# A change to a kernel

A Trainium2 kernel in raw Bass. Each change is traced through the code before it is run; then its result is given, and at the end why.

## The inputs

From the reference program:

~~~python
D_MODEL = 1024
BATCH = 1
SEQ = 512
DEPTH = 2
HEAD_DIM = 64
A_Q_HEADS = 8
A_KV_HEADS = 2
WINDOW = 128
ROPE_DIM = HEAD_DIM // 4
ROPE_THETA = 500000.0
B_HEADS = 4
B_DK = 64
B_DV = 64
C_HEADS = 4
C_DK = 64
C_DV = 64
CONV_WIDTH = 4
CHUNK = 64
D_FF = -(-8 * D_MODEL // (3 * 256)) * 256
D_MIX = A_Q_HEADS * HEAD_DIM + B_HEADS * B_DV + C_HEADS * C_DV
C_CONV_CH = C_HEADS * (2 * C_DK + C_DV)
IN_SIZES = (A_Q_HEADS * HEAD_DIM, A_KV_HEADS * HEAD_DIM, A_KV_HEADS * HEAD_DIM,
            B_HEADS * B_DK, B_HEADS * B_DK, B_HEADS * B_DV, B_HEADS * B_DV,
            C_CONV_CH, C_HEADS * C_DV, C_HEADS, C_HEADS)
D_IN = sum(IN_SIZES)
NORM_EPS = 1e-6
SSD_EXPAND = 2
SSD_INNER = SSD_EXPAND * D_MODEL
SSD_HEAD_DIM = 64
SSD_HEADS = SSD_INNER // SSD_HEAD_DIM
SSD_GROUPS = 4
SSD_STATE = 128
SSD_CONV = 5
SSD_CHUNK = 128
SSD_CONV_CH = SSD_INNER + 2 * SSD_GROUPS * SSD_STATE
DIFF_HEAD_DIM = 64
DIFF_HEADS = D_MODEL // (2 * DIFF_HEAD_DIM)
Q_BLOCK = 128
def setup_inputs(seed=0):
    out = dict(first_inputs(seed))
    for name, value in second_inputs(seed + 1).items():
        if name != "x":
            out[name + "_2"] = value
    return out
def setup_inputs(seed=0):
    import zlib
    import numpy as np
    out = dict(_drawn_inputs(seed))
    spreads = {}
    factors = {'attn_q_norm': 8.0,
     'attn_k_norm': 8.0,
     'attn_sinks': 8.0,
     'hgrn_out_norm': 6.538,
     'gdn_out_norm': 8.0,
     'norm_ffn': 2.742,
     'mem_2': 6.445,
     'conv_b_2': 64.0,
     'd_skip_2': 200.0,
     'ssd_norm_w_2': 200.0,
     'diff_lam_2': 8.0,
     'diff_norm_w_2': 64.0,
     'w_mem_kv_2': 6.172,
     'w_br_cross_2': 6.148,
     'gate_b_2': 8.0,
     'ln_g_2': 3.986,
     'ln_b_2': 3.894}
    for name, (base, spread) in spreads.items():
        noise = np.random.default_rng([zlib.crc32(name.encode()), seed]).standard_normal(out[name].shape)
        drawn = base * np.exp(spread * noise) if base else spread * noise
        out[name] = __import__('jax').numpy.asarray(drawn.astype(out[name].dtype))
    for name, factor in factors.items():
        out[name] = (out[name] * factor).astype(out[name].dtype)
    return out
~~~

## The kernel

This version passes the check below. Parts that the changes do not touch are left out, as marked.

~~~python
import math
from contextlib import ExitStack
import concourse.bass as bass
from concourse import mybir
F32 = mybir.dt.float32
F32R = mybir.dt.float32r
I32 = mybir.dt.int32
ALU = mybir.AluOpType
ACT = mybir.ActivationFunctionType
AX = mybir.AxisListType.X
D = 1024
S = 512
FF = 2816
# ... lines 14 to 35 left out
class Sem:
    def __init__(self, handle):
        self.handle, self.n = handle, 0
    def up(self, by=1):
        self.n += by
        return self.handle, by
# ... lines 42 to 47 left out
    def then_inc(self, sem, by):
        return self
# ... lines 50 to 56 left out
class Engine:
    def __init__(self, name, e, done):
        self.name, self.e, self.done, self.known = name, e, done, {}
        self.t = 0.0
    def wait_ge(self, *marks):
        for mark in marks:
            if mark is not None and self.known.get(mark[0], 0) < mark[1]:
                self.e.wait_ge(mark[0].handle, mark[1])
                self.known[mark[0]] = mark[1]
    def now(self):
        return (self.done, self.done.n) if self.done.n else None
    def own(self):
        if self.done.n:
            self.wait_ge((self.done, self.done.n))
class Tensor(Engine):
    def mm(self, o, pairs):
        for i, (l, r) in enumerate(pairs):
            stop = i == len(pairs) - 1
            ins = self.e.matmul(o, l, r, start=i == 0, stop=stop)
            self.t += max(width(r) / 596, 0.21)
        ins.then_inc(*self.done.up())
        return self.now()
    def add(self, o, l, r, stop=False):
        self.e.matmul(o, l, r, start=False, stop=stop).then_inc(*self.done.up())
        self.t += 0.21
        return self.now()
    def tr(self, o, i, ident):
        self.e.transpose(o, i, ident).then_inc(*self.done.up())
        self.t += 0.11
        return self.now()
class Vector(Engine):
    def tt(self, o, a, b, op, par=False):
        if not par:
            self.own()
        self.e.tensor_tensor(o, a, b, op).then_inc(*self.done.up())
        return self.now()
    def ts(self, o, a, s1, s2, op0, op1=None, par=False):
        if not par:
            self.own()
        if op1 is None:
            self.e.tensor_scalar(o, a, s1, None, op0).then_inc(*self.done.up())
        else:
            self.e.tensor_scalar(o, a, s1, s2, op0, op1).then_inc(*self.done.up())
        return self.now()
    def stt(self, o, a, s1, b, op0, op1, par=False):
        if not par:
            self.own()
        self.e.scalar_tensor_tensor(out=o, in0=a, scalar=s1, in1=b, op0=op0, op1=op1).then_inc(*self.done.up())
        return self.now()
    def red(self, o, a, op, par=False):
        if not par:
            self.own()
        self.e.tensor_reduce(o, a, AX, op).then_inc(*self.done.up())
        return self.now()
    def rec(self, o, a, par=False):
        if not par:
            self.own()
        self.e.reciprocal(o, a).then_inc(*self.done.up())
        return self.now()
    def cp(self, o, a, par=False):
        if not par:
            self.own()
        self.e.tensor_copy(o, a).then_inc(*self.done.up())
        return self.now()
    def zero(self, o):
        self.own()
        self.e.memset(o, 0.0).then_inc(*self.done.up())
        return self.now()
    def fill(self, o, x):
        self.e.memset(o, x).then_inc(*self.done.up())
    def scan(self, o, a, b, par=False):
        if not par:
            self.own()
        self.e.tensor_tensor_scan(o, a, b, 0.0, ALU.mult, ALU.add).then_inc(*self.done.up())
        return self.now()
    def pred(self, o, mask, a):
        self.e.copy_predicated(o, mask, a).then_inc(*self.done.up())
        return self.now()
    def bn_stats(self, o, a):
        self.own()
        self.e.bn_stats(o, a).then_inc(*self.done.up())
        return self.now()
    def bn_aggr(self, o, a):
        self.own()
        self.e.bn_aggr(o, a).then_inc(*self.done.up())
        return self.now()
class Scalar(Engine):
    def act(self, o, a, f, scale=1.0, bias=None, acc=None, par=False):
        if not par:
            self.own()
        kw = dict(scale=scale)
        if bias is not None:
            kw["bias"] = bias
        if acc is not None:
            kw["accum_out"] = acc
        self.e.activation(o, a, f, **kw).then_inc(*self.done.up())
        return self.now()
    def cp(self, o, a, par=False):
        return self.act(o, a, ACT.Copy, par=par)
class Dma(Engine):
    def move(self, sem, out, in_):
        if sem.n:
            self.wait_ge((sem, sem.n))
        self.e.dma_start(out, in_).then_inc(*sem.up(16))
        return (sem, sem.n)
def width(ap):
    n = 1
    for s in ap.shape[1:]:
        n *= s
    return n
# ... lines 167 to 172 left out
    def __init__(self, key, w, n0, nw, kt, x, ev, nt=4, by_token=True, ns=512, ready=(), before=None, after=None,
                 fence=False, ks=KS, m0=0, pool="gemm", cost_ev=(0.7, 0)):
        self.key, self.w, self.n0, self.nw, self.kt, self.x, self.ev = key, w, n0, nw, kt, x, ev
        self.nt, self.by_token, self.ns, self.ready = nt, by_token, ns, ready
        self.before, self.after, self.fence = before or {}, after or {}, fence
        self.cost = 1 if isinstance(x, tuple) else 2
        self.ks, self.m0, self.pool, self.cost_ev = ks, m0, pool, cost_ev
        self.pairs = by_token and nw == 256 and pool == "main"
        self.chunks = [("gemm", self, k0) for k0 in range(0, kt, ks)]
    def tile(self, m):
        return ((self.key, m // 2 * 2), m % 2 * 256) if self.pairs else ((self.key, m), 0)
class Ada:
    def __init__(self, l, nb, scr, last=None):
        self.key, self.l, self.nb, self.scr, self.fence, self.cost = ("ada", l, nb), l, nb, scr, False, 0
        self.ks, self.nw = KS, 512
        self.last = last
        self.chunks = [("ada", self, k0) for k0 in range(0, 8, KS)]
def braid(a, b):
    a, b, out = list(a), list(b), []
    while a or b:
        if a:
            out.append(a.pop(0))
        if b:
            out.append(b.pop(0))
# ... lines 197 to 199 left out
def lookahead(group, warm):
    held = {n: group[n][1].cost for n in range(warm)}
    nxt, out = warm, []
    for n in range(len(group)):
        now, used = [], sum(held.values())
        while nxt < len(group):
# ... lines 206 to 210 left out
            held[nxt] = cost
            used += cost
            now.append(nxt)
            nxt += 1
        held.pop(n)
        out.append(now)
    return out
def program(nc, T, out):
    ctx = ExitStack()
    with ctx:
        def sb(name, shape, dt=F32):
            return ctx.enter_context(nc.sbuf_tensor(name, shape, dt))
        def sem(name):
            s = Sem(ctx.enter_context(nc.semaphore(name)))
            sems.append(s)
            return s
        sems = []
        cst = sb("cst", [128, K_NF])
        X = sb("X", [128, 4, D])
        with nc.sbuf_tensor("HTh", [128, 8, S], F32R) as hh, nc.sbuf_tensor("HTl", [128, 8, S], F32R) as hl:
            HT = (hh, hl)
        HF = sb("HF", [128, 2, 4096])
        SPL = [(sb(f"sph{i}", [128, KS, 512], F32R), sb(f"spl{i}", [128, KS, 512], F32R)) for i in range(NSP)]
        RG = [sb(f"ring{i}", [128, KS, 512]) for i in range(RING)]
        with nc.sbuf_tensor("arena_r", [128, ARENA], F32R) as ARr:
            pass
        AR = sb("arena", [128, ARENA])
        c2 = sb("c2", [128, NC2])
        r2 = sb("r2", [128, NR2])
        c1s = sb("c1", [128, 2, NC1])
        modt = sb("modt", [128, 2, 48])
        r1 = r2[:, 0:NR1]
# ... lines 243 to 249 stand in the diff
        Gd = nc.dram_tensor("gd", (4, 128, 3072), F32, kind="Internal").ap()
        Dg = nc.dram_tensor("dgd", (4, 128, 1024), F32, kind="Internal").ap()
        Cg = nc.dram_tensor("cgd", (4, 128, 1024), F32, kind="Internal").ap()
        GTd = nc.dram_tensor("gtd", (2, 2048), F32, kind="Internal").ap()
        KVd = nc.dram_tensor("kvd", (2, 128, 4096), F32, kind="Internal").ap()
        Xd = nc.dram_tensor("xd", (128, 4, 1024), F32, kind="Internal").ap()
        banks = [ctx.enter_context(nc.psum_tensor(f"ps{i}", [128, 512], F32)) for i in range(8)]
        pe_done, dve_done, act_done, pool_done, sp_done = [sem(n) for n in (
            "pe_done", "dve_done", "act_done", "pool_done", "sp_done")]
        ld = {n: sem(f"ld_{n}") for n in ("cst", "pos", "x", "c", "c1", "nf", "xsave", "xback", "r1", "gtb", "gtrow", "gtrow2",
# ... lines 260 to 266 left out
        at = Marks()
        bank_of, plans, past = {}, {}, set()
# ... lines 269 to 276 left out
        U = cst[:, K_U:K_U + 128]
# ... lines 278 to 283 left out
        def ar(off, *shape, of=None):
# ... lines 285 to 291 left out
            elif len(shape) == 3:
                v = v.rearrange("p (a b c) -> p a b c", a=shape[0], b=shape[1])
            return v
        def take(pe, key, pool="side"):
            i = POOLS[pool][lane[pool] % len(POOLS[pool])]
            lane[pool] += 1
            pe.wait_ge(at["free", held_by[i]] if i in held_by else None)
            held_by[i] = key
            bank_of[key] = banks[i]
            return banks[i]
        def weave(q, phase, main, sides, gates=(), chain=(), turn=1 << 30):
# ... lines 303 to 327 left out
            def can():
                out = []
                for n, _, after, first in sides:
                    if n not in over and all(x in over for x in after):
                        c = first.get(count.get(n, 0), 0) if isinstance(first, dict) else first
                        if all(met(x) for x in (c if isinstance(c, list) else [c])):
                            out.append((due.get(n, 0), n))
# ... lines 335 to 344 left out
            others = [n for n, _, _, _ in sides if n not in chain]
            while "main" not in over:
                if slot >= turn:
# ... lines 348 to 352 left out
                    if who is None:
                        go_on()
                        continue
                    step(who)
                    slot += who == "main"
                    continue
# ... lines 359 to 363 left out
                for _ in range(STEPS):
                    who = pick([(d, n) for d, n in can() if d <= q.t + SLACK])
                    if who is None:
                        break
                    step(who)
            slot = 1 << 30
# ... lines 370 to 376 stand in the diff
                c = dict(kind=kind, b=b, k0=k0, id=len(order))
                if kind == "gemm":
                    c["ws"] = n_split[0]
                    n_split[0] += 1
                    if b.cost == 2:
                        c["xs"] = n_split[0]
                        n_split[0] += 1
                    for k in ("ws", "xs"):
                        if k in c:
                            split_of[c[k]] = len(order)
                order.append(c)
            groups[name] = g
        n_split, split_of = [0], {}
        def view(z, ks, cols):
            if ks == KS:
                return z[:, :, 0:cols]
            return z.rearrange("p a b -> p (a b)").rearrange("p (a b) -> p a b", a=ks)[:, :, 0:cols]
        def ring(c):
            i = c["id"]
# ... lines 396 to 398 left out
            return view(RG[i % RING], c["b"].ks, c["b"].nw)
        def halves_of(n, ks, cols):
            return [view(SPL[n % NSP][j], ks, cols) for j in range(2)]
        def spare(n):
            return at["run", split_of[n - NSP]] if n >= NSP else None
        def x_of(c):
            b = c["b"]
            return b.x[:, c["k0"]:c["k0"] + b.ks, 0:b.ns]
        def act_ready(a, c):
# ... lines 408 to 410 left out
            a.wait_ge(at["ring", c["id"]], spare(c["ws"]))
            hi, _ = halves_of(c["ws"], b.ks, b.nw)
            at["hi", c["id"]] = a.cp(hi, ring(c), par=True)
            if b.cost == 2:
                a.wait_ge(*[at[k] for k in (b.ready(c["k0"]) if callable(b.ready) else b.ready)], spare(c["xs"]))
                hi, _ = halves_of(c["xs"], b.ks, b.ns)
                at["xhi", c["id"]] = a.cp(hi, x_of(c), par=True)
        def dve_ready(v, c):
            b = c["b"]
            if c["kind"] == "ada":
                acc = b.scr[0]
                v.wait_ge(at["ring", c["id"]])
                if c["k0"] == 0:
                    v.wait_ge(at[b.last] if b.last else None)
                for k in range(c["k0"], c["k0"] + KS):
                    w = ring(c)[:, k - c["k0"], :]
                    if k == 0:
                        v.ts(acc, w, cond[:, 0:1], None, ALU.mult)
                    else:
                        v.stt(acc, w, cond[:, k:k + 1], acc, ALU.mult, ALU.add)
                at["ring_read", c["id"]] = v.now()
                if c["k0"] + KS == 8:
                    at["adasum", b.l, b.nb] = v.now()
                return
            hi, lo = halves_of(c["ws"], b.ks, b.nw)
            v.wait_ge(at["hi", c["id"]])
            at["lo", c["id"]] = at["ring_read", c["id"]] = v.tt(lo, ring(c), hi.bitcast(F32), ALU.subtract, par=True)
            if b.cost == 2:
                hi, lo = halves_of(c["xs"], b.ks, b.ns)
                v.wait_ge(at["xhi", c["id"]])
                at["xlo", c["id"]] = v.tt(lo, x_of(c), hi.bitcast(F32), ALU.subtract, par=True)
        READY = dict(act=act_ready, dve=dve_ready)
        def warm_up(q, name, first, end):
            g = groups[name]
            for n in range(first, end):
                READY[q.name](q, order[g["base"] + n])
        def main_pe(pe, name):
            g = groups[name]
            for n in range(len(g["items"])):
                c = order[g["base"] + n]
                b, k0 = c["b"], c["k0"]
                load_d = sum(1.25 * max(order[g["base"] + j]["b"].cost, 1) for j in g["ahead"][n])
                if c["kind"] == "ada":
                    if k0 + KS == 8:
# ... lines 455 to 462 left out
                        at["ada", b.l, b.nb] = pe.now()
                    at["run", c["id"]] = pe.now()
                    yield (load_d, 0)
                    continue
                wh, wl = halves_of(c["ws"], b.ks, b.nw)
                if b.cost == 2:
                    xh, xl = halves_of(c["xs"], b.ks, b.ns)
# ... lines 470 to 475 stand in the diff
                    pe.wait_ge(*[at[k] for k in b.ready(k0)])
# ... lines 477 to 484 stand in the diff
                        pe.wait_ge(at["nfr"])
                        pe.e.matmul(bank[:, :], NFr[0][0:1, :], zero.to_broadcast([1, 512]), start=True, stop=False)
                    i = 0
                    for k in range(b.ks):
                        for w, x in ((wh, xh), (wh, xl), (wl, xh)):
                            l, r = (x[:, k, ms], w[:, k, :]) if b.by_token else (w[:, k, ms], x[:, k, :])
                            ins = pe.e.matmul(o, l, r, start=k0 == 0 and i == 0 and not b.pairs,
                                              stop=k0 + b.ks == b.kt and i == 3 * b.ks - 1 and (c0 > 0 or not b.pairs))
                            i += 1
                            pe.t += max(width(r) / 2260, 0.115)
                    ins.then_inc(*pe.done.up())
                    if k0 + b.ks == b.kt:
                        at[b.key, m] = pe.now()
                    if m == b.nt - 1:
                        at["run", c["id"]] = pe.now()
                    d, a = b.cost_ev if k0 + b.ks == b.kt else (0, 0)
                    yield (load_d * (m == 0) + d, load_d * (m == 0) + a)
        def main_of(q, name):
            g = groups[name]
            for n in range(len(g["items"])):
                c = order[g["base"] + n]
                b, k0 = c["b"], c["k0"]
                if k0 == 0 and c["kind"] == "gemm" and q.name in b.before:
                    b.before[q.name](q)
# ... lines 509 to 515 stand in the diff
                        ADA[q.name](q, b)
                    yield
                    continue
                for m in range(b.nt):
                    if k0 + b.ks == b.kt and q.name in b.ev:
                        bank, c0 = b.tile(m)
                        for mm in (m - 1, m) if c0 else () if b.pairs else (m,):
                            _, cc = b.tile(mm)
                            o = bank_of[bank][:, cc:cc + (b.nw if b.by_token else b.ns)]
                            q.wait_ge(at[b.key, m])
                            freed = b.ev[q.name](q, b.m0 + mm, o)
                        if (c0 or not b.pairs) and freed is not None:
                            at["free", bank] = freed
                    if k0 + b.ks == b.kt and m == b.nt - 1 and q.name in b.after:
# ... lines 530 to 533 left out
        def ada_dve(v, b):
# ... lines 535 to 547 left out
            at["mod", b.l, b.nb] = v.now()
        def ada_pool(p, b):
            row, part = b.scr[1], b.nb // 2
            if part in (2, 5):
                n0 = (part // 3) * 1024 + (b.nb % 2) * 512
                p.wait_ge(at["adasum", b.l, b.nb], (gt_stored, gt_stored.n) if gt_stored.n else None)
                at["gtb", b.l, b.nb] = p.move(ld["gtb"], row, T["gtb"][b.l][n0:n0 + 512].partition_broadcast(128))
                p.wait_ge(at["gtsum", b.l, b.nb])
                at["gt", b.l, part // 3] = p.move(gt_stored, GTd[b.l:b.l + 1, n0:n0 + 512], row[0:1, :])
# ... lines 557 to 559 left out
        def rstd_dve(v, key, buf, scale, eps):
            at[key, "ms"] = v.ts(buf, buf, scale, eps, ALU.mult, ALU.add)
            v.wait_ge(at[key, "root"])
            at[key, "rstd"] = v.rec(buf, buf)
        def rstd_act(a, key, buf):
            a.wait_ge(at[key, "ms"])
# ... lines 566 to 602 left out
        def angles_dve(v, l):
# ... lines 604 to 606 left out
            for which, (n, o, kf) in enumerate(((8, 0, K_F8), (32, 16, K_F32))):
                ang, rn = [sm[:, 120 + 128 * i:120 + 128 * i + 4 * n].rearrange("p (m n) -> p m n", m=4) for i in range(2)]
                v.tt(ang, bc(cst[:, kf:kf + n], 1, 4), bc(pf[:, 4 * which:4 * which + 4], 2, n), ALU.mult)
                for cos in (1, 0):
                    dst = tabs[:, :, o + (0 if cos else n):o + (0 if cos else n) + n]
                    v.ts(rn, ang, 1.0 / TWO_PI, 0.25 * cos, ALU.mult, ALU.add)
                    v.ts(rn, rn, MAGIC, None, ALU.add)
                    v.ts(rn, rn, -MAGIC, None, ALU.add)
# ... lines 615 to 617 left out
                    v.ts(dst, dst, math.pi / 2 * cos, None, ALU.add)
                    at["angles"] = v.ts(dst, dst, 3.1415925, -3.1415925, ALU.min, ALU.max)
                    yield
            yield
        def angles_act(a, l):
            for _ in range(4):
# ... lines 624 to 627 left out
        xn = ar(0, 4, 1024)
        def norm0(q):
# ... lines 630 to 634 left out
            elif q.name == "act":
# ... lines 636 to 641 left out
            elif q.name == "dve":
                yield
                q.wait_ge(at[key, "square", 3])
                rstd_dve(q, key, sm[:, 600:604], 1.0 / D, 1e-6)
                yield
                for m in (0, 2):
                    at[key, "xn", m] = q.ts(xn[:, m, :], X[:, m, :], sm[:, 600 + m:601 + m], None, ALU.mult, par=m > 0)
                at[key, "xn", "half"] = q.now()
                yield
# ... lines 651 to 663 stand in the diff
            j = ar(ARENA - 1024, 1024)
            for m in range(4):
                a.wait_ge(at[marks[m]])
                at[key, "square", m] = a.act(j, X[:, m, :], ACT.Square, acc=sm[:, 600 + m:601 + m])
        def norm_scale(a, key):
            a.wait_ge(at[key, "rstd"])
# ... lines 670 to 679 stand in the diff
        def ht_pe(pe, key, src, marks):
            for k in range(8):
                bank = take(pe, (key, "ht", k))
                pe.wait_ge(*[at[x] for x in marks])
# ... lines 684 to 689 stand in the diff
                    warm_up(a, key, 2, 3)
                f = scr[:, k % 2, :]
                if scale is None:
                    a.wait_ge(at[key, "htt", k])
                    f = bank_of[key, "ht", k][:, :]
                elif k % 2:
                    bank = bank_of[key, "ht", k]
                    a.wait_ge(at[key, "htt", k], at[key, "htl", k - 2] if k > 1 else None)
                    a.wait_ge(*[at[x] for x in marks(k)])
                    t = a.act(f, bank[:, :], ACT.Identity, scale=scale[:, k:k + 1], bias=bias[:, k:k + 1], par=k > 1)
                    at["free", (key, "ht", k)] = t
                    a.wait_ge(t)
                else:
                    a.wait_ge(at[key, "htf", k])
# ... lines 704 to 711 stand in the diff
                elif k % 2 == 0:
                    bank = bank_of[key, "ht", k]
                    v.wait_ge(at[key, "htt", k], at[key, "htl", k - 2] if k > 1 else None)
                    t = v.ts(f, bank[:, :], scale[:, k:k + 1], bias[:, k:k + 1], ALU.mult, ALU.add, par=k > 1)
                    at[key, "htf", k] = at["free", (key, "ht", k)] = t
                v.wait_ge(at[key, "hth", k])
                at[key, "htl", k] = v.tt(HT[1][:, k, :], f, HT[0][:, k, :].bitcast(F32), ALU.subtract, par=True)
                if scale is None:
                    at["free", (key, "ht", k)] = at[key, "htl", k]
# ... lines 721 to 732 left out
        CIN = [X.rearrange("p m a -> p (m a)")[:, 516 * i:516 * i + 516] for i in range(6)]
# ... lines 734 to 739 left out
        def ht_ready(key, ks):
            return lambda k0: [(key, "hth", k0 + ks - 1), (key, "htl", k0 + ks - 1)]
        def mix_blocks(l):
            W = T["w_in"][l]
# ... lines 744 to 847 left out
        def att_dve(v, l):
            v.wait_ge(at["q", l], at["kv", l], at["r1", l], at["tabs"])
# ... lines 850 to 872 left out
            for n in range(10):
                if 0 < n < 9:
                    m, j = UA[n - 1]
                    SC, (mx, su, es) = sc_of(j), small_a(j)
                    _, kw = keys_of(m)
# ... lines 878 to 900 left out
        def att_act(a, l):
# ... lines 902 to 914 left out
            for n in range(10):
# ... lines 916 to 922 left out
                if n < 8:
                    m, j = UA[n]
                    SC, (mx, su, es) = sc_of(j), small_a(j)
                    _, kw = keys_of(m)
# ... lines 927 to 1209 left out
        def finish_dve(v, l, which, m, o, ss, gate):
            v.wait_ge(at[(which, l, m), "root"])
# ... lines 1212 to 1236 left out
        KB, QD, KG = [ar(O_C + 516 + 1024 * i, 4, 256) for i in range(3)]
# ... lines 1238 to 1257 left out
        def gdn_pe(pe, l):
# ... lines 1259 to 1271 left out
            for m in range(4):
                bank = take(pe, ("g5", l, m), "gdn")
                pe.e.matmul(bank.rearrange("p (h t) -> p h t", h=4), NFr[0][:, :], bc(NFr[1][:, :], 1, 4), start=True, stop=False)
                for h in range(4):
                    ins = pe.e.matmul(bank[:, h * 128:(h + 1) * 128], v3(gg)[:, m, h:h + 1].to_broadcast([128, 128]), U,
                                      start=False, stop=h == 3)
                pe.t += 1.1
                ins.then_inc(*pe.done.up())
# ... lines 1280 to 1282 left out
            for m in range(4):
                yield (2.7, 0)
                for half in range(2):
                    bank = take(pe, ("tr", l, m, half), "gdn")
                    pe.wait_ge(at["qkn", l, m])
                    for u in range(4 - 2 * half):
                        src = ((TOK[:, m, 0:256], TOK[:, m, 256:512]), (KB[:, m, :], QD[:, m, :]))[half][u // 2]
# ... lines 1290 to 1380 left out
        def values_pe(pe, l, m):
            bank = take(pe, ("vn", l, m), "vn")
            pe.wait_ge(at["nw", l], at["qt", l])
# ... lines 1384 to 1393 left out
        def gdn_act(a, l):
# ... lines 1395 to 1425 left out
            for m in range(4):
                yield
                for half in range(2):
                    k = 4 - 2 * half
                    a.wait_ge(at["tr_t", l, m, half])
# ... lines 1431 to 1441 left out
        def inv_act(a, l):
# ... lines 1443 to 1450 left out
            for half in range(2):
                a.wait_ge(at["qt_t", l, half])
# ... lines 1453 to 1644 left out
        def residual_pool(p, l, g, gt, marks):
            p.wait_ge(*[at[x] for x in marks], at["gt", l, g])
            at[("res", l, g), "gate"] = p.move(ld["gtrow" if g == 0 else "gtrow2"], gt,
                                               GTd[l, g * 1024:g * 1024 + 1024].partition_broadcast(128))
        def ffn_blocks(l):
            HTR = ht_ready(("ffn", l), KS)
            def gate_act(c0):
                def ev(a, c, p):
                    t = at["hgate", l, c0 + c] = a.act(H2[:, c0 + c, :], p, ACT.Silu, par=True)
                    return t
                return ev
            def up_dve(c0):
                def ev(v, c, p):
                    h = H2[:, c0 + c, :]
                    v.wait_ge(at["hgate", l, c0 + c])
                    t = at["hup", l, c0 + c] = v.tt(h, h, p, ALU.mult, par=True)
# ... lines 1661 to 1663 left out
            for nb in range(6):
                nw = min(512, FF - nb * 512)
                out.append(Block(("gate", l, nb), T["w_gate"][l], nb * 512, nw, 8, HT, dict(act=gate_act(4 * nb)), nt=nw // 128,
                                 by_token=False, ready=HTR))
                out.append(Block(("up", l, nb), T["w_up"][l], nb * 512, nw, 8, HT, dict(dve=up_dve(4 * nb)), nt=nw // 128,
                                 by_token=False, ready=HTR))
            rs = residual(l, 1, ar(11264, 2, 512), ar(12288, 1024))
            def gate_row(p):
                residual_pool(p, l, 1, ar(12288, 1024), [(("up", l, 5), 1)])
            down = [Block(("down", l, nb), T["w_down"][l], nb * 512, 512, 22, H2, rs(nb),
                          ready=lambda k0: [("hup", l, k0), ("hup", l, k0 + 1)],
                          before=dict(pool=gate_row) if nb == 0 else None) for nb in range(2)]
            return out, down
        def ada_chunks(which, off):
            scr = [ar(off + 512 * i, 512) for i in range(4)]
            out = []
            for n, (l, nb) in enumerate(which):
                out.append(Ada(l, nb, scr[n % 3:n % 3 + 1] + scr[3:], ("ada",) + which[n - 3] if n > 2 else None))
            return chunks(out)
        def plan_first(l):
# ... lines 1684 to 1691 left out
            wout = [Block(("wo", l, nb), T["w_out"][l], nb * 512, 512, 8, MIX, rs(nb), pool="wout",
                          ready=lambda k0: mixed[max(0, k0 // 2 - 1)]) for nb in range(2)]
            group(("mix", l), braid(w_in, extra) + chunks(mem) + chunks(wout), 3)
            up, down = ffn_blocks(l)
            up, down = chunks(up), chunks(down)
            if l == 0:
                up = braid(up, ada_chunks([(0, 10), (0, 11)] + [(1, nb) for nb in range(12)], 14336))
# ... lines 1699 to 1710 stand in the diff
                weave(q, ("ada0",), main(q, ("ada0",)), [("norm", norm0(q), (), 0)],
                      {1: [("norm", 1)], 10: [("norm", 2)], 12: [("norm", 99)]})
            mods = modt[:, l, :]
            scr = ar(4096, 2, 512)
            def mod_marks(nb):
                return lambda k: [("mod", l, nb + k // 4), ("mod", l, nb + 2 + k // 4)]
# ... lines 1717 to 1725 stand in the diff
                q.wait_ge(at["r1", l])
                if l == 0:
                    warm_up(q, k, 0, 2)
                else:
# ... lines 1730 to 1736 stand in the diff
                norm_dve(q, k)
                ht_dve(q, k, mods[:, 32:40], mods[:, 24:32], scr)
            elif q.name == "act":
# ... lines 1740 to 1746 stand in the diff
        BT = X[:, 0:2, :].rearrange("p a (b c) -> p (a b) c", c=512)
        CTt = X[:, 2:4, :].rearrange("p a (b c) -> p (a b) c", c=512)
        BTK = ar(16384, 4, 512)
        STt = ar(18432, 4, 512)
        R4 = 20480
# ... lines 1752 to 1759 left out
        WDm = (slice(0, 3), slice(1, 4))
# ... lines 1761 to 1773 left out
        def proj_blocks(l):
            W = T["w_in_2"][l]
            HTR = ht_ready(("proj", l), KS)
# ... lines 1777 to 1786 left out
            def stores(dst, n0, kind, n):
                def act(a, m, p):
                    i = (n + m) % 3
                    g = STG[:, i, :]
                    if kind == "silu":
                        a.wait_ge(at["stg", l, n + m - 3] if n + m > 2 else None)
                        at["stg_a", l, n + m] = a.act(g, p, ACT.Tanh, scale=0.5)
                    else:
                        a.wait_ge(at["stg_v", l, n + m])
                        at["stg_a", l, n + m] = a.act(g, g, ACT.Tanh, scale=0.5)
# ... lines 1797 to 1826 left out
                def act(a, m, p):
                    n = 4 * g + m
                    a.wait_ge(at["yz", l, n - 3] if n > 2 else at["stg", l, (39, 37, 38)[n]])
                    t = at["zs", l, n] = a.act(STG[:, n % 3, :], p, ACT.Silu, par=True)
                    return t
# ... lines 1832 to 1928 left out
        def ssd_pe(pe, l):
# ... lines 1930 to 1945 left out
            for n in range(34):
                for d in range(2):
                    if n > 1 and d == 0:
# ... lines 1949 to 1952 left out
                        for h in range(4):
                            c0 = 256 * pq + 64 * h
# ... lines 1955 to 1960 left out
        def segments_pe(pe, l, n):
            g, m, q = SSD[n]
            pair = [take(pe, ("seg", l, n, d), "seg") for d in range(2)]
            pe.wait_ge(at["cumt", l], at["nfr"])
# ... lines 1965 to 1967 left out
            for h in range(4):
                for d in range(2):
                    rows, one = slice(64 * d, 64 * d + 64), 64 * d + 32 * (m // 2) + 8 * g + 4 * q + h
                    ins = pe.e.matmul(pair[d][:, h * 128:(h + 1) * 128], ident[rows, one:one + 1].to_broadcast([64, 128]),
                                      CUMT[rows, m % 2 * 128:m % 2 * 128 + 128], start=False, stop=h == 3)
                    if h == 3:
                        ins.then_inc(*pe.done.up())
                        at["seg", l, n, d] = pe.now()
            pe.t += 1.2
        def scores_pe(pe, l, g):
            bank = take(pe, ("cbt", l, g), "last")
            pe.wait_ge(*[at["xbc", l, i] for i in range(16, 24)])
            for m in range(4):
                ms = slice(m * 128, (m + 1) * 128)
# ... lines 1982 to 2171 left out
        def layer_in(p, l):
            at["c2", l] = p.move(ld["c2"], c2[:, :], T["c2"][l])
            at["r2", l] = p.move(ld["r2"], r2[:, :], T["r2"][l].partition_broadcast(128))
        def branch(l, which, w, kt, x, bufs, marks, scaled):
# ... lines 2176 to 2181 left out
            def pool_before(p):
# ... lines 2183 to 2193 left out
                p.wait_ge(*[at["stg", l, 8 * which + j] for j in range(8)], *[at[x] for x in marks])
# ... lines 2195 to 2260 left out
        def diff_pe(pe, l):
            yield (1.5, 1)
            for n in range(36):
# ... lines 2264 to 2274 left out
                if n < 32:
                    h, m = UN[n]
                    for c in range(2):
                        bank = take(pe, ("ds", l, n, c))
                        pe.wait_ge(at["turned", l, h // 4])
# ... lines 2280 to 2314 left out
        def diff_act(a, l):
# ... lines 2316 to 2318 left out
            for n in range(36):
# ... lines 2320 to 2323 left out
                if n < 32:
                    i = n % 3
                    mn = mx_d[:, n % 4, :]
                    for c in range(2):
                        a.wait_ge(at["dmax", l, n], at["wt_t", l, n - 3] if n >= 3 else at["turned", l, 1])
# ... lines 2329 to 2353 left out
        def dnorm_act(a, l):
            gain = c2[:, C2["diff"]:C2["diff"] + 1]
            for nb in range(2):
# ... lines 2357 to 2363 left out
                for k in (4 * nb, 4 * nb + 2):
                    for kk in (k, k + 1):
                        a.wait_ge(at["yd_t", l, kk], at["so", l, nb])
                        at["ydn", l, kk] = at["free", ("ydt", l, kk)] = a.act(YD[:, kk, :], bank_of["ydt", l, kk][:, :], ACT.Copy,
                                                                             scale=gain, par=True)
# ... lines 2369 to 2398 left out
        def cross_pe(pe, l, i):
            PX, PXT, _, _ = cross_bufs(i)
# ... lines 2401 to 2449 left out
        def cross_act(a, l, i):
            PX, PXT, _, _ = cross_bufs(i)
# ... lines 2452 to 2525 left out
                def act(a, m, p):
                    a.wait_ge(at["var", l, m])
                    at["sd", l, m] = a.act(MVr[:, m, 1:2], MVr[:, m, 1:2], ACT.Sqrt, bias=eps[:, 1:2])
                    if m:
                        scale_act(a, m - 1)
# ... lines 2531 to 2542 left out
        def second_sides(q, l):
# ... lines 2544 to 2553 left out
            half = pass_steps(16)
            passes = {0: [("conv0", 99), ("conv1", 99), ("ssd", unit(18))], half: ("ssd", unit(34))}
# ... lines 2556 to 2573 left out
        def second_gates(l):
            k, out = ("proj", l), {}
            s = lambda *key: slot_after(k, key)
            def gate(slot, name, n):
                out.setdefault(slot, []).append((name, n))
# ... lines 2579 to 2592 left out
            gate(b3, "mgt", 2)
            gate(b3 + 8, "mgt", 99)
            return out
        def second(q, l):
            k = ("proj", l)
            scr = ar(0, 2, 512)
# ... lines 2599 to 2607 stand in the diff
                q.wait_ge(at["c2", l], at["r2", l])
                ht_dve(q, k, gain, bias, scr)
                q.ts(hw2, c2[:, 0:144], 0.5, None, ALU.mult)
                for z in CV:
                    q.zero(z[:, 0:2])
                    at["cv0", l] = q.zero(z[:, 514:516])
            elif q.name == "act":
# ... lines 2615 to 2621 stand in the diff
                for _ in finish_x(q, 1):
                    pass
        def rest_pe(pe, l):
            for _ in range(4):
                yield (2.4, 0)
        def finish_x(v, l):
            v.wait_ge(at["lng", l], at["lnb", l])
            for m in range(4):
                v.wait_ge(at["xnorm", l, m], None if l else at[("proj", 1), "htt", 7])
                v.tt(X[:, m, :], X[:, m, :], LNG, ALU.mult, par=True)
                at["x_out", l, m] = v.tt(X[:, m, :], X[:, m, :], LNB, ALU.add)
# ... lines 2633 to 2665 left out
        def sp_program(e):
            s = Dma("sp", e, sp_done)
            start_sp(s)
            for c in order:
                b, k0 = c["b"], c["k0"]
                later_sp(s, c["id"])
                s.wait_ge(at["ring_read", c["id"] - RING] if c["id"] >= EARLY + RING else None)
# ... lines 2673 to 2682 left out
        for run in (pe_program, dve_program, act_program, pool_program, sp_program):
            run(Dry())
        at.counting = False
# ... lines 2686 to 2716 left out
def layout(i):
# ... lines 2718 to 2722 left out
    c1, r1, c2, r2, gtb = [], [], [], [], []
# ... lines 2724 to 2737 left out
    o.update(c1=np.stack(c1), r1=np.stack(r1), c2=np.stack(c2), r2=np.stack(r2), gtb=np.stack(gtb))
# ... lines 2739 to 2742 left out
    wo = a["w_out"]
# ... lines 2744 to 2749 left out
def kernel(**inputs):
# ... lines 2751 to 2754 left out
    arrays, T = {}, {}
    for name, v in layout(inputs).items():
        v = np.ascontiguousarray(v)
        arrays["in_" + name] = v
        T[name] = nc.dram_tensor("in_" + name, v.shape, mybir.dt.from_np(v.dtype), kind="ExternalInput").ap()
# ... lines 2760 to 2763 left out
~~~

## The check

Each version is built for the chip and then run in the instruction-level simulator with its race detector on. The run must end, and the outputs must be finite and agree with the reference within bounds. A version can fail by a data race, a semaphore race, a deadlock, NaN or inf, wrong values, a read of memory that it has not written, or a refusal by the build. The simulator fills memory that was never written with NaN and refuses most reads of bytes that still belong to an earlier tile.

## Change 1, to the kernel above

~~~diff
--- before.py
+++ after.py
@@ -243,7 +243,7 @@
         NFr = [sb(f"nfr{i}", [128, 128], F32R) for i in range(3)]
         zero = NFr[0][0:1, 1:2]
         sm = sb("sm", [128, 608])
-        eps = sb("eps", [128, 2])
+        eps = sb("eps", [128, 3])
         tabs = sb("tabs", [128, 4, 80])
         pos = sb("pos", [128, 8], I32)
         Zd = nc.dram_tensor("zd", (4, 128, 2048), F32, kind="Internal").ap()
@@ -370,7 +370,7 @@
             while len(over) < len(gens):
                 go_on()
             plans[phase] = plan
-        groups, order, then = {}, [], {}
+        groups, order, then, turned = {}, [], {}, {}
         def group(name, items, warm=0):
             g = dict(items=items, warm=warm, ahead=lookahead(items, warm), base=len(order))
             for n, (kind, b, k0) in enumerate(items):
@@ -470,6 +470,15 @@
                 else:
                     xh, xl = [z[:, k0:k0 + b.ks, 0:b.ns] for z in b.x]
                 pe.wait_ge(at["lo", c["id"]])
+                if n < 8 // b.ks and name in turned:
+                    if n == 0:
+                        first_products(pe, b, wh, wl, xh, xl, name)
+                        at["run", c["id"]] = pe.now()
+                        for m in range(b.nt):
+                            yield (load_d * (m == 0), load_d * (m == 0))
+                        continue
+                    for _ in range(b.ks):
+                        next(turned[name], None)
                 if b.cost == 2:
                     pe.wait_ge(at["xlo", c["id"]])
                 elif callable(b.ready):
@@ -477,8 +486,8 @@
                 elif k0 == 0:
                     pe.wait_ge(*[at[k] for k in b.ready])
                 for m in range(b.nt):
-                    name, c0 = b.tile(m)
-                    bank = take(pe, name, b.pool) if k0 == 0 and c0 == 0 else bank_of[name]
+                    held, c0 = b.tile(m)
+                    bank = take(pe, held, b.pool) if k0 == 0 and c0 == 0 else bank_of[held]
                     o = bank[:, c0:c0 + (b.nw if b.by_token else b.ns)]
                     ms = slice((b.m0 + m) * 128, (b.m0 + m + 1) * 128)
                     if b.pairs and k0 == 0 and c0 == 0:
@@ -509,7 +518,7 @@
                 if q.name in READY:
                     for j in g["ahead"][n]:
                         READY[q.name](q, order[g["base"] + j])
-                    if n == len(g["items"]) - 1 and name in then:
+                    if n == len(g["items"]) - 1 and name in then and q.name == "act":
                         warm_up(q, then[name], 0, 2)
                 if c["kind"] == "ada":
                     if k0 + KS == 8 and q.name in ADA:
@@ -651,13 +660,12 @@
         def norm_act(a, key, marks):
             j = ar(ARENA - 1024, 1024)
             a.wait_ge(at["eps"])
+            a.act(eps[:, 2:3], eps[:, 0:1], ACT.Sqrt)
             for m in range(4):
                 ss = sm[:, 600 + m:601 + m]
                 a.wait_ge(at[marks[m]])
                 a.act(j, X[:, m, :], ACT.Square, acc=ss)
                 at[key, "root", m] = a.act(ss, ss, ACT.Sqrt, scale=1.0 / D, bias=eps[:, 0:1])
-            a.wait_ge(at[key, "rstd", 0])
-            at[key, "xn", 1] = a.act(xn[:, 1, :], X[:, 1, :], ACT.Copy, scale=sm[:, 601:602], par=True)
             a.wait_ge(at[key, "rstd", 3])
             at[key, "xn", 3] = a.act(xn[:, 3, 512:1024], X[:, 3, 512:1024], ACT.Copy, scale=sm[:, 603:604], par=True)
         def norm_squares(a, key, marks):
@@ -670,10 +678,10 @@
             for m in (1, 3):
                 at[key, "xn", m] = a.act(xn[:, m, :], X[:, m, :], ACT.Copy, scale=sm[:, 600 + m:601 + m], par=m > 1)
         def norm_dve(v, key):
-            v.wait_ge(at[key, "root", 2])
-            at[key, "rstd", 0] = v.rec(sm[:, 600:603], sm[:, 600:603])
-            for m in (0, 2):
-                at[key, "xn", m] = v.ts(xn[:, m, :], X[:, m, :], sm[:, 600 + m:601 + m], None, ALU.mult, par=m > 0)
+            for m in range(3):
+                v.wait_ge(at[key, "root", m])
+                v.rec(sm[:, 600 + m:601 + m], sm[:, 600 + m:601 + m], par=m > 0)
+                at[key, "xn", m] = v.ts(xn[:, m, :], X[:, m, :], sm[:, 600 + m:601 + m], None, ALU.mult)
             v.wait_ge(at[key, "root", 3])
             at[key, "rstd", 3] = v.rec(sm[:, 603:604], sm[:, 603:604], par=True)
             at[key, "xn", "half"] = v.ts(xn[:, 3, 0:512], X[:, 3, 0:512], sm[:, 603:604], None, ALU.mult)
@@ -684,6 +692,31 @@
                 for m in range(4):
                     t = pe.tr(bank[:, m * 128:(m + 1) * 128], src[:, m, k * 128:(k + 1) * 128], ident)
                 at[key, "htt", k] = t
+                yield
+        def ht_begin(pe, key, src, marks):
+            turned[key] = ht_pe(pe, key, src, marks)
+            for _ in range(4):
+                next(turned[key])
+        def first_products(pe, b, wh, wl, xh, xl, key):
+            outs = []
+            for m in range(b.nt):
+                name, c0 = b.tile(m)
+                bank = take(pe, name, b.pool) if c0 == 0 else bank_of[name]
+                outs.append(bank[:, c0:c0 + (b.nw if b.by_token else b.ns)])
+                if b.pairs and c0 == 0:
+                    pe.wait_ge(at["nfr"])
+                    pe.e.matmul(bank[:, :], NFr[0][0:1, :], zero.to_broadcast([1, 512]), start=True, stop=False)
+            for k in range(b.ks):
+                pe.wait_ge(at[key, "hth", k], at[key, "htl", k])
+                for m, o in enumerate(outs):
+                    ms = slice(m * 128, (m + 1) * 128)
+                    for i, (w, x) in enumerate(((wh, xh), (wh, xl), (wl, xh))):
+                        l, r = (x[:, k, ms], w[:, k, :]) if b.by_token else (w[:, k, ms], x[:, k, :])
+                        ins = pe.e.matmul(o, l, r, start=k == 0 and i == 0 and not b.pairs, stop=False)
+                        pe.t += max(width(r) / 2260, 0.115)
+            ins.then_inc(*pe.done.up())
+            for _ in range(b.ks):
+                next(turned[key], None)
         def ht_act(a, key, scale, bias, scr, marks=None):
             for k in range(8):
                 if k == 4:
@@ -704,8 +737,8 @@
                 at[key, "hth", k] = a.cp(HT[0][:, k, :], f, par=True)
         def ht_dve(v, key, scale, bias, scr):
             for k in range(8):
-                if k == 4:
-                    warm_up(v, key, 2, 3)
+                if k in (0, 2, 4):
+                    warm_up(v, key, k // 2, k // 2 + 1)
                 f = scr[:, k % 2, :]
                 if scale is None:
                     f = bank_of[key, "ht", k][:, :]
@@ -1699,12 +1732,14 @@
             group(("ffn", l), up + down, 3)
             then["mix", l] = ("ffn", l)
             then["ffn", l] = ("proj", 0) if l else ("mix", 1)
+        def r1_in(p, l):
+            at["r1", l] = p.move(ld["r1"], r1, T["r1"][l].partition_broadcast(128))
         def first(q, l):
             k = ("mix", l)
             old = [("in", "x")] * 4 if l == 0 else [(("res", 0, 1), "x", m) for m in range(4)]
             if q.name == "pool":
-                q.wait_ge(at[("down", 0, 1), 3] if l else None)
-                at["r1", l] = q.move(ld["r1"], r1, T["r1"][l].partition_broadcast(128))
+                if l == 0:
+                    r1_in(q, 0)
                 q.wait_ge(*[at[x] for x in old], at["mod", 0, 3])
                 at["xsave", l] = q.move(ld["xsave"], Xd, X[:, :, :])
             if l == 0:
@@ -1717,9 +1752,7 @@
             if q.name == "dve":
                 q.wait_ge(at["r1", l])
                 q.ts(hw1, c1s[:, l, C1["conv"]:C1["conv"] + 24], 0.5, None, ALU.mult)
-                if l == 0:
-                    warm_up(q, k, 0, 2)
-                else:
+                if l:
                     norm_dve(q, k)
                 ht_dve(q, k, mods[:, 8:16], mods[:, 0:8], scr)
             elif q.name == "act":
@@ -1730,7 +1763,7 @@
                     norm_act(q, k, old)
                 ht_act(q, k, mods[:, 8:16], mods[:, 0:8], scr, mod_marks(0))
             elif q.name == "pe":
-                ht_pe(q, k, xn, [(k, "xn", m) for m in (0, 1, 2, "half", 3)])
+                ht_begin(q, k, xn, [(k, "xn", m) for m in (0, 1, 2, "half", 3)])
             weave(q, k, main(q, k), mixers(q, l), mix_gates(l), CHAIN, slot_after(k, ("hvb", l, 1)))
             k = ("ffn", l)
             if q.name == "dve":
@@ -1740,7 +1773,13 @@
                 norm_act(q, k, [(("res", l, 0), "x", m) for m in range(4)])
                 ht_act(q, k, mods[:, 32:40], mods[:, 24:32], scr, mod_marks(6))
             elif q.name == "pe":
-                ht_pe(q, k, xn, [(k, "xn", m) for m in (0, 1, 2, "half", 3)])
+                ht_begin(q, k, xn, [(k, "xn", m) for m in (0, 1, 2, "half", 3)])
+            elif q.name == "pool":
+                q.wait_ge(*[at[("res", l, 0), "x", m] for m in range(4)])
+                if l == 0:
+                    r1_in(q, 1)
+                else:
+                    layer_in(q, 0)
             weave(q, k, main(q, k), [])
         XS = ar(0, 4, 4, 512)
         Y = ar(8192, 4, 4, 512)
@@ -2599,9 +2638,6 @@
             old = [(("res", 1, 1), "x", m) for m in range(4)] if l == 0 else [("xnorm", 0, m) for m in (0, 1, 2, "half", 3)]
             gain, bias = (None, None) if l == 0 else [c2[:, C2[n]:C2[n] + 8] for n in ("lng", "lnb")]
             if q.name == "pool":
-                if l == 0:
-                    q.wait_ge(at[("wo", 1, 1), 3])
-                    layer_in(q, 0)
                 q.wait_ge(*[at[x] for x in (old if l == 0 else [("x_out", 0, m) for m in range(4)])])
                 at["xsave2", l] = q.move(ld["xsave"], Xd, X[:, :, :])
             elif q.name == "dve":
@@ -2615,7 +2651,7 @@
                 q.wait_ge(at["c2", l], at["r2", l])
                 ht_act(q, k, gain, bias, scr, lambda k: [])
             elif q.name == "pe":
-                ht_pe(q, k, X, old)
+                ht_begin(q, k, X, old)
             rest = side(q, pe=rest_pe, dve=finish_x)(q, 0)
             weave(q, k, main(q, k), second_sides(q, l) + [("rest", rest, (), 0)] * l, second_gates(l))
             if l and q.name == "dve":
~~~

### Trace

1. Hunks, in order.
 - `eps` grows from `[128, 2]` to `[128, 3]`.
 - A dict `turned` is added.
 - `main_pe` sends the first chunk of a group in `turned` to `first_products`, and later early chunks advance the transpose generator.
 - The inner `name` becomes `held`.
 - The end-of-group `warm_up(..., 0, 2)` stays on ACT only.
 - `norm_act` gains a Sqrt into `eps[:, 2:3]` and loses `xn` row 1.
 - `norm_dve` works row by row for rows 0 to 2.
 - `ht_pe` yields per k, and `ht_begin` runs four.
 - `ht_dve` warms chunks 0, 1 and 2 at k = 0, 2 and 4.
 - `r1_in(1)` and `layer_in(0)` move into the pool's ffn part.

2. `eps`. The Sqrt reads column 0 after `a.wait_ge(at["eps"])` and writes column 2, which no printed line reads. `act` without `par` waits on ACT's own count, so repeated writes are ordered. Growth is 4 bytes per partition; fp32 placement stays element aligned. Closed.

3. The rename. Previously `name, c0 = b.tile(m)` overwrote the group name inside `main_pe`; `name in turned` now needs it intact. After the rename, `bank` and `o` come from `held`, and the later marks use `b.key`. `first_products` has its own local `name` and uses `key` for marks. Closed.

4. Generator count. `ht_begin` makes k = 0..3. `8 // b.ks` with ks = 2 is 4. At n = 0, `first_products` advances by 2 (k = 4, 5); at n = 1 by 2 (k = 6, 7); at n = 2 and 3 `next(..., None)` is harmless. In a group braided with Ada chunks, n = 1 takes the `ada` branch and `continue`s first; then n = 2 advances k = 6, 7. All eight occur either way. With ks = 4, n = 0 already finishes them. The dry run leaves a stale generator, but `ht_begin` replaces `turned[key]` before each weave, and no printed line gives `("ada0",)` an entry.

5. Yields. For n = 0 the new branch yields `b.nt` times; `main_of` also yields per m. The plan stays in step.

6. Does the interleaving make a cycle?
 - PE at n = 0 waits `at["lo", c["id"]]`, which DVE makes at k = 0 from ACT's `hi`, made in the previous group or in layer 0's warm-up.
 - It then waits hth/htl 0 and 1, which need htt 0 and 1, already issued.
 - DVE at k = 2 makes chunk 1's `lo`, needing no further transpose.
 - DVE at k = 4 waits `hi` of chunk 2, which ACT makes at its own k = 4 before needing htt 4.
 - PE makes htt 4 and 5 after hth/htl 1.
 - With ks = 2, for htt 6 and 7, PE waits `lo` of chunk 1, or of chunk 2 when braided; both precede DVE's k = 6; with ks = 4, n = 0 makes them after hth/htl 3.
 - Chunk n = 2 with k0 = 2 waits hth/htl 3, produced from the first four transposes.
 No cycle appears.

7. Banks. Transposes take from pool `side`; the first block takes from its own pool. A cycle would need `side` to rotate onto a bank just taken by an unfinished tile of that block. `POOLS` is left out (lines 269 to 276), so disjointness is not printed. The mix weave interleaves side takes with pending main tiles, which points to separate banks there; for the default `gemm` pool in ffn this stays open.

8. Accumulation flags. For pairs, the zero matmul with `start=True` covers the bank before either half, and no later product starts again. Otherwise each m has its own bank, and `start` is true only at k = 0, i = 0. Alternating over m interleaves groups in different banks, or disjoint columns cleared once. That fits the zero-region rule of the Trainium skill's PSUM page. The first block's next chunk has k0 > 0, so no second start. `ms` omits `b.m0`; the default is 0, and the first blocks of ffn print no other value.

9. `at["run"]` for chunk 0 is taken after the trailing transposes, a later PE count than the last product. Since matmuls complete in program order, reuse of the split slots is guarded.

10. DVE norm. Row m waits `root` m, takes the reciprocal in place, and the following `ts` waits on DVE's own count, so the scalar pointer is not stale. ACT leaves that column after `root`. The only printed wait on `rstd, 0` was removed with it.
 Does writing `xn` row 0 after root 0, not root 2, hit live bytes? Root 0 follows the `x, 0` mark. For mix 1 the arena held `H2`; its splits all finish before the last down chunk's first product, since PE waits `xlo`, and residual row 0 follows that product. For wout, `MIX` is split likewise if its block has cost 2, and `MIX` is passed like `H2`. Residual scratch on DVE is ordered by the own wait. Closed as far as printed.

11. Late transposes against overwrites of `xn` or `X`. ACT and DVE enter the weave only after hth 7, hence htt 7. `finish_x` also waits `at[("proj", 1), "htt", 7]`. `H2` evictions come after `ht_act`. DMA writers in the omitted lines cannot be checked.

12. DVE's delayed `lo` delays `ring_read`, so SP may stop at chunk base + RING. DVE's wait before that is `r1`, `c2` or `r2`, all issued by the pool, or ACT's `root`. No printed SP dependency closes a loop.

13. Pool. `r1` aliases `r2[:, 0:NR1]`. `r1_in(1)` now waits all `res 0, 0, x` marks; these follow wout, which needs every mixer's output, so layer 0's readers are past. `layer_in(0)` waits the `res 1, 0` marks, stronger than the former `("wo", 1, 1), 3`. The pool part of `wout` precedes these waits, and ffn's pool work comes after, so DVE's residual does not depend on them. DVE still waits `at["r1", 1]`. The two `r1` moves stay ordered on one semaphore by `move`. `layer_in` is defined before the programs run.

14. Can a PE side step before k = 7 wait on ACT or DVE work inside the weave? ffn has no sides; mix and proj sides are gated by counts largely unprinted. It would be a deadlock, but nothing shown causes it.

15. Weighing. No certain fault was found. The riskiest new access is PE reading `HT` per k in `first_products`, closed by `pe.wait_ge(at[key, "hth", k], at[key, "htl", k])`. The residual risk is a deadlock through bank pools or early side steps. The forecast is a pass.

Verdict before the run: it passes the check (chance of passing: 80 in 100).

### Result

The version passed the check. It also gave the right result on a Trainium2 chip.

## Why change 1 passed

A near version failed with a data race:

~~~text
RaceCondition: Single-core race (core 0)
WRITE(arena) without proper synchronization with prior op READ(arena) which is DVE instruction #666, but this WRITE is only synchronized with DVE instructions through #664.
Prior Instruction I-21351 : DVE TensorTensor wait:S[act_done]>=345 out=[dt.float32r@spl3_set:[[1024, 128], [1, 1024]]] in=[dt.float32@arena_set+24708:[[25732, 128], [1, 1024]], dt.float32@sph3_set:[[1024, 128], [1, 1024]]] op=AluOpType.subtract  update:S[dve_done]++1
[cut]
~~~

From that version to this one:

~~~diff
--- before.py
+++ after.py
@@ -244,5 +244,5 @@
         zero = NFr[0][0:1, 1:2]
         sm = sb("sm", [128, 608])
-        eps = sb("eps", [128, 2])
+        eps = sb("eps", [128, 3])
         tabs = sb("tabs", [128, 4, 80])
         pos = sb("pos", [128, 8], I32)
@@ -661,5 +661,5 @@
             j = ar(ARENA - 1024, 1024)
             a.wait_ge(at["eps"])
-            a.act(j[:, 0:1], eps[:, 0:1], ACT.Sqrt)
+            a.act(eps[:, 2:3], eps[:, 0:1], ACT.Sqrt)
             for m in range(4):
                 ss = sm[:, 600 + m:601 + m]
~~~

The easiest place to break is the early Sqrt in `norm_act`. It runs before any `a.wait_ge(at[marks[m]])`, so its output must not be memory that DVE may still read. `a.act(eps[:, 2:3], eps[:, 0:1], ACT.Sqrt)` writes a new column that no printed line reads, after `a.wait_ge(at["eps"])`.

The near version wrote `j[:, 0:1]`, with `j = ar(ARENA - 1024, 1024)`. The message's read has a row pitch of 25732 and covers 1024 elements from 24708. Since 24708 + 1024 = 25732, it is the arena's last 1024 elements, where `j` lies. The reader is a DVE subtract into `spl3`, the form of `v.tt(lo, x_of(c), hi.bitcast(F32), ...)`. The printed part does not name the writer, but the repair moves only the Sqrt's output, into a column added for it, and passes, so the writer is the Sqrt. It was ordered through DVE #664 only, while the read is #666.

The deciding rule is in the message: a write needs synchronization with the earlier read on another engine. The Trainium skill likewise says engines synchronize only through semaphores. In the kernel before the change, the first `j` write was the Square, behind `a.wait_ge(at[marks[m]])`; that Square keeps its wait here.

The trace in hindsight. The forecast was right. Step 2 decided it: the Sqrt's output is a private `eps` column. The trace did not see that this placement before the marks was the risk, and named the `HT` reads in `first_products` as the riskiest access.

Step 12 is false: "DVE's wait before that is `r1`, `c2` or `r2`, all issued by the pool, or ACT's `root`". Chunk 0's `lo` also waits `at["hi", c["id"]]`, and chunk 1's, at k = 2, comes after `hth` 0 and 1, hence after PE's `htt`.

Steps 7, 10, 11, 13 and 14 rested partly on left-out lines (pools, mixers, residual, DMA writers, gates). The pass settles their doubts for this version: no deadlock or race was reported, and the chip gave the right result.

To carry over. When an instruction is added ahead of a function's waits, even a dummy activation, check that its output bytes have no reader on another engine still pending; scratch that was safe behind a later wait may not be safe there.
